# A change to a kernel

A Trainium2 kernel in raw Bass. Each change is traced through the code before it is run; then its result is given, and at the end why.

## The inputs

From the reference program:

~~~python
D_MODEL = 1024
BATCH = 1
SEQ = 2048
DEPTH = 1
DEC_BATCH = 8
DEC_SEQ = 8
PAST_LEN = 4096
PAGE_SIZE = 128
N_HEADS = 8
HEAD_DIM = 64
N_KV_HEADS = 2
ATTN_WIDTH = N_HEADS * HEAD_DIM
KV_WIDTH = N_KV_HEADS * HEAD_DIM
IDX_HEADS = 8
IDX_DIM = 64
IDX_ROPE_DIM = 32
TOPK_MAX = 256
CONV_CH = D_MODEL - ATTN_WIDTH
CONV_W = 31
D_FF = 2816
FFN_CONV_W = 3
PLE_DIM = 256
ROPE_THETA = 10000.0
EPS = 1e-6
Q_BLOCK = 128
NEG = -1e30
IN_Q = ATTN_WIDTH
IN_K = IN_Q + KV_WIDTH
IN_V = IN_K + KV_WIDTH
IN_QI = IN_V + IDX_HEADS * IDX_DIM
IN_KI = IN_QI + IDX_DIM
IN_WI = IN_KI + IDX_HEADS
D_IN = IN_WI + 2 * CONV_CH
kernel_name = 'hymba_dsa_conformer_convffn_step'
~~~

The reference program's inputs, by name, type and shape:

~~~text
x_prompt: float32 [1, 2048, 1024]
x_sample: float32 [8, 8, 1024]
p_prompt: float32 [1, 1, 2048, 256]
p_sample: float32 [1, 8, 8, 256]
cache_k: float32 [1, 320, 128, 2, 64]
cache_v: float32 [1, 320, 128, 2, 64]
cache_idx_k: float32 [1, 320, 128, 64]
state_conv: float32 [1, 8, 30, 512]
state_ffn_conv: float32 [1, 8, 2, 5632]
page_table: int32 [8, 32]
g_mix: float32 [1, 1024]
w_in: float32 [1, 1024, 2376]
g_idx_k: float32 [1, 64]
b_idx_k: float32 [1, 64]
w_dw: float32 [1, 31, 512]
b_dw: float32 [1, 512]
g_conv_ln: float32 [1, 512]
b_conv_ln: float32 [1, 512]
w_out: float32 [1, 1024, 1024]
g_ffn: float32 [1, 1024]
w_up: float32 [1, 1024, 5632]
w_ffn_conv: float32 [1, 3, 5632]
b_ffn_conv: float32 [1, 5632]
w_down: float32 [1, 2816, 1024]
g_ple: float32 [1, 1024]
w_ple_gate: float32 [1, 1024, 1024]
w_ple: float32 [1, 256, 1024]
g_final: float32 [1024]
~~~

## The kernel

This version passes the check below. Parts that the changes do not touch are left out, as marked.

~~~python
from contextlib import ExitStack
import numpy as np
import concourse.bass as bass
from concourse import mybir
F32 = mybir.dt.float32
BF16 = mybir.dt.bfloat16
I32 = mybir.dt.int32
I16 = mybir.dt.int16
ALU = mybir.AluOpType
ACT = mybir.ActivationFunctionType
AX_X = mybir.AxisListType.X
P = 128
D = 1024
KT_D = D // P
SEQ = 2048
DEC_B = 8
DEC_T = 8
NS = DEC_B * DEC_T
PAST = 4096
PAGE = 128
N_PAGES = PAST // PAGE
# ... lines 22 to 24 left out
CONV_W = 31
D_FF = 2816
FT = D_FF // P
PLE = 256
TILE = 512
# ... lines 30 to 36 left out
IN_PAIRS = 9
OUT_PAIRS = KT_D // 2
UP_PAIRS = FT
# ... lines 40 to 43 left out
class Counts:
    def __init__(self, eng):
        self.eng, self.n, self.loops = eng, {}, []
    def now(self, sem, off=0):
        v = self.n.get(sem.name, 0) + off
        for i, per in self.loops:
            if sem.name in per:
                v = i * per[sem.name] + v
        return v
    def next(self, sem, k=1):
        self.n[sem.name] = self.n.get(sem.name, 0) + k
        return self.now(sem)
class Turns:
    def __init__(self, counts, turns, per):
        self.c, self.turns, self.per = counts, turns, {s.name: k for s, k in per.items()}
    def __enter__(self):
        self.ctx = self.c.eng.Fori(0, self.turns)
        i = self.ctx.__enter__()
        self.start = dict(self.c.n)
        self.c.loops.append((i, self.per))
        return i
    def __exit__(self, kind, exc, tb):
        self.c.loops.pop()
        if kind is None:
            for s in set(self.c.n) | set(self.per):
                grown = self.c.n.get(s, 0) - self.start.get(s, 0)
                assert grown == self.per.get(s, 0), (s, grown, self.per.get(s, 0))
                self.c.n[s] = self.start.get(s, 0) + grown * self.turns
        return self.ctx.__exit__(kind, exc, tb)
def build(nc, a, out):
    ctx = ExitStack()
    with ctx:
        def sb(name, shape, dt=F32):
            return ctx.enter_context(nc.sbuf_tensor(name, shape, dt))
        def sem(name):
            return ctx.enter_context(nc.semaphore(name))
        H = sb("residual", [P, KT_D, TILE])
        RING = sb("weight_ring", [P, 2, 2048])
        ROPE = sb("rope_tables", [P, 4, TILE])
        GLU = sb("glu", [P, 4 * (CONV_W - 1 + TILE)])
        SQ = sb("squares", [P, 2, TILE])
# ... lines 85 to 93 left out
        CARS = sb("ffn_carry_sample", [P, 2 * FT, DEC_B * 2])
# ... lines 95 to 101 left out
        WV = sb("w_v_wi", [P, KT_D, P + HEADS])
        WPLE = sb("w_ple", [P, 2, D])
        GAIN = sb("gains", [P, 4, KT_D])
        IDXLN = sb("idx_ln", [P, 2])
        DWW = sb("dw_w", [P, 4, CONV_W])
        DWB = sb("dw_b", [P, 3, 4])
# ... lines 108 to 113 left out
        COUNT = sb("count", [P, 1])
# ... lines 115 to 118 left out
        PTAB = sb("page_table", [1, DEC_B * N_PAGES], I32)
# ... lines 120 to 134 left out
        XC = view(0, [KT_D, TILE])
        XN = view(4096, [KT_D, TILE])
# ... lines 137 to 151 left out
        XCs = view(0, [KT_D, NS])
        XNs = view(512, [KT_D, NS])
# ... lines 154 to 159 left out
        KIS = view(L0, [4, PAST])
# ... lines 161 to 164 left out
        VB = view(L0 + 8192, [2, N_PAGES * P])
# ... lines 166 to 171 left out
        QB = view(S0 + ES + 2592, [DEC_B, 64])
# ... lines 173 to 175 left out
        UBs = view(U0 + FT * TILE, [2 * DEC_B * (DEC_T + 2)])
        TCs = view(U0 + FT * TILE + 1028, [2, NS])
        SLs = view(U0 + FT * TILE + 2052, [NS])
        PS = ctx.enter_context(nc.psum_tensor("ps", [P, 8, 512], F32))
        PP = [PS[:, b, :] for b in range(4)]
        AUX = PS[:, 4, :]
        NRM = PS[:, 5, :]
        TOK = PS[:, 6, :]
# ... lines 184 to 190 stand in the diff
        sq_full = sem("square_ready")
        sq_free = sem("square_slot_free")
        rs_full = sem("std_ready")
        xn_full = sem("normed_ready")
        raw_full = sem("raw_ready")
# ... lines 196 to 198 left out
        var_in = sem("idx_key_squared")
        kin_full = sem("idx_key_normed")
        rope_done = sem("rope_done")
        sig_full = sem("glu_sigmoid_ready")
        glu_done = sem("glu_ready")
# ... lines 204 to 209 stand in the diff
        tok_full = sem("token_major_ready")
        tok_used = sem("token_major_copied")
        pair_free = sem("pair_banks_free")
        up_in = sem("up_rows_ready")
        up_conv = sem("up_convolved")
# ... lines 215 to 218 left out
        gate_done = sem("gate_added")
        y_full = sem("y_ready")
# ... lines 221 to 242 left out
        ki_full = sem("idx_pages_loaded")
# ... lines 244 to 252 left out
        got = {name: nc.dram_tensor("gathered_" + name, [DEC_B * N_PAGES, rows, PAGE], F32, kind="Internal").ap()
               for name, rows in (("idx", HD), ("k", P), ("v", PAGE))}
        BLOCKS = SEQ // P
        QUARTER = DEC_B * N_PAGES // N_TILES
        S_READ_PROMPT = sum((b // 4 + 1) * HEADS for b in range(BLOCKS) if (b + 1) * P > TOPK)
        MM_P, MM_O, MM_UP, MM_DOWN, MM_GATE = 18, 8, 2 * FT, 2 * KT_D, KT_D
        MM_TILE = MM_P + MM_O + MM_UP + MM_DOWN + MM_GATE
        PF_TILE = OUT_PAIRS + UP_PAIRS + KT_D
        class Tile:
            def __init__(self, g):
# ... lines 263 to 265 left out
                self.t = DEC_T if s else TILE
                self.b = DEC_B if s else 1
                self.c0 = g * TILE
                self.cols = slice(self.c0, self.c0 + self.n)
                self.m = NS if s else P
# ... lines 271 to 276 stand in the diff
                self.q = Qs if s else Q
                self.qi = QIs if s else QI
                self.kt = KTs if s else KT[:, self.cols]
                self.kit = KITs if s else KIT[:, self.cols]
                self.af = AFs if s else AF
# ... lines 282 to 284 left out
            def glu(self, j):
                w = self.b * (CONV_W - 1 + self.t)
                return GLU[:, j * w:(j + 1) * w].rearrange("p (b t) -> p b t", b=self.b)
# ... lines 288 to 295 left out
        def _(sp):
            n = Counts(sp)
            item = [0]
            def fetch(src, width, uses):
                s = item[0] % 2
                if n.loops or item[0] >= 2:
                    sp.wait_ge(mm_done, n.now(mm_done))
                n.next(mm_done, uses)
                item[0] += 1
                sp.dma_start(RING[:, s, 0:width], src).then_inc(w_full[s], 16)
            def stream(src, first, count, width, uses, before):
                start = item[0]
                if start == 0:
                    fetch(src[first], width, 0)
                    fetch(src[first + 1], width, uses)
                    first, count = first + 2, count - 2
                elif before != uses:
                    fetch(src[first], width, before)
                    fetch(src[first + 1], width, uses)
                    first, count = first + 2, count - 2
                base = item[0]
                with Turns(n, count // 2, {mm_done: 2 * uses}) as i:
                    for s in range(2):
                        fetch(src[i * 2 + (first + s), :, :], width, uses)
                item[0] = base + 2 * (count // 2)
                if count % 2:
                    fetch(src[first + count - 1], width, uses)
            def pages(dst, src, first, done):
                sp.dma_start(dst.rearrange("p (g k) -> p g k", k=PAGE),
# ... lines 325 to 336 stand in the diff
                            sp.wait_ge(nf_full, BLOCKS + 1)
                        else:
                            sp.wait_ge(s_read, S_READ_PROMPT + 36 + 9 * bp)
                        for b in range(2):
                            pages(KB[:, b, :], got["k"], (2 * bp + b) * N_PAGES, k_full)
                        if bp:
                            sp.wait_ge(o_used, BLOCKS + 1 + bp)
                        for b in range(2):
                            pages(VB[:, b, :], got["v"], (2 * bp + b) * N_PAGES, v_full)
                stream(a["w_pairs"], IN_PAIRS, OUT_PAIRS + UP_PAIRS, 2048, 2, 2)
                stream(a["w_down"], 0, DOWN_HALVES, HALF_FT * P, 1, 2)
                stream(a["w_pairs"], IN_PAIRS + OUT_PAIRS + UP_PAIRS, GATE_PAIRS, 2048, 2, 1)
        @block.gpsimd
        def _(pl):
            n = Counts(pl)
            for dst, name in ((MM, "mats"), (NDIAG, "ndiag"), (SELB, "selb"), (CM, "cm"), (CMS, "cms"),
                              (WV, "w_vwi"), (WPLE, "w_ple"), (GAIN, "gain"), (IDXLN, "idxln"), (DWW, "dww"),
                              (DWB, "dwb"), (FCW, "fcw"), (BITS, "bits")):
                pl.dma_start(dst[:], a[name]).then_inc(c_full, 16)
            pl.dma_start(PTAB[:, :], a["page_table"]).then_inc(pt_load, 16)
            pl.memset(EPSC[:, :], EPS)
            pl.memset(TINY[:, :], 0.0)
            pl.memset(GLU[:, :], 0.0)
# ... lines 360 to 366 stand in the diff
            for t in tiles:
                g, cols = t.g, t.cols
                if t.sample:
                    for j in range(4):
                        pl.dma_start(t.glu(j)[:, :, 0:CONV_W - 1], a["conv_st"][:, j, :, :]).then_inc(rest_full, 16)
                    pl.dma_start(CARS[:, :, :], a["ffn_st"]).then_inc(rest_full, 16)
                else:
                    pl.wait_ge(pt_load, 16)
                    with pl.Fori(g * QUARTER, (g + 1) * QUARTER) as i:
                        page = pl.value_load(PTAB[0:1, bass.ds(i, 1)], min_val=0, max_val=a["idx_t"].shape[0] - 1)
                        for name in ("idx", "k", "v"):
                            pl.dma_start(got[name][bass.ds(i, 1), :, :], a[name + "_t"][bass.ds(page, 1), :, :])\
                                .then_inc(gathered, 16)
                pl.wait_ge(rope_done, 10 * g + 2)
                pl.dma_start(out["k"][:, cols], t.kt).then_inc(io_out, 16)
                pl.dma_start(out["ki"][:, cols], t.kit[0:64, :]).then_inc(io_out, 16)
                stored += 32
                pl.wait_ge(tok_used, 4 * g + t.blocks)
                if t.sample:
                    pl.dma_start(out["v"][cols, :], Vs[0:NS, 0, :]).then_inc(io_out, 16)
                else:
                    pl.dma_start(out["v"][cols, :].rearrange("(b p) n -> p b n", p=P),
                                 V[:, 4 * g:4 * g + 4, :]).then_inc(io_out, 16)
                stored += 16
                if g >= N_TILES - 1:
                    pl.wait_ge(glu_done, 4 * g + 4)
                    for j in range(4):
                        dst = out["conv_s"][:, j, :, :] if t.sample else out["conv_p"][:, j:j + 1, :]
                        pl.dma_start(dst, t.glu(j)[:, :, t.t:t.t + CONV_W - 1]).then_inc(io_out, 16)
                        stored += 16
# ... lines 397 to 405 stand in the diff
                    stored += 16
                if t.sample:
                    pl.dma_start(out["ffn_s"], CARS[:, :, :]).then_inc(io_out, 16)
                    stored += 16
                pl.wait_ge(y_out, 16 * (g + 1))
                pl.wait_ge(io_out, stored)
                pl.sem_inc(tile_done, 1)
        @block.tensor
        def _(pe):
# ... lines 415 to 418 left out
            def sum_squares(t, matrix, count):
                for k in range(count):
                    pe.wait_ge(sq_full, n.next(sq_full))
                    mm(NRM[:, 0:t.n], mat[matrix], SQ[:, sqs[0] % 2, 0:t.n], start=k == 0, stop=k == count - 1)\
# ... lines 423 to 429 left out
            def pair(t, banks, src, normed=False):
                s = weights()
                w = RING[:, s, :].rearrange("p (m k n) -> p m k n", m=2, k=KT_D)
                for m in range(2):
                    for k in range(KT_D):
                        if normed and m == 0:
                            pe.wait_ge(xn_full, n.next(xn_full))
                        ins = mm(banks[m][:, 0:t.n], w[:, m, k, :], src[:, k, 0:t.n], start=k == 0,
                                 stop=k == KT_D - 1)
                    ins.then_inc(mm_done, 1)
            def to_aux(t, ready, matrix, src):
                pe.wait_ge(ready, n.next(ready))
                pe.wait_ge(aux_free, n.next(aux_free))
                mm(AUXB[aux[0] % 2][:, 0:t.n], mat[matrix], src, start=True, stop=True).then_inc(aux_full, 1)
                aux[0] += 1
            def in_proj(t):
# ... lines 446 to 457 left out
                for j in range(4):
                    if j >= 2:
                        pe.wait_ge(glu_done, 4 * t.g + j - 1)
# ... lines 461 to 464 left out
                for b in range(t.blocks):
                    if toks[0]:
                        pe.wait_ge(tok_used, toks[0])
                    for k in range(KT_D):
                        ins = mm(TOK[0:t.m, 0:P + HEADS], t.xn[:, k, b * P:b * P + t.m], WV[:, k, :],
                                 start=k == 0, stop=k == KT_D - 1)
                    ins.then_inc(tok_full, 1)
                    toks[0] += 1
            def conv(t):
# ... lines 474 to 480 stand in the diff
                tap(0, 0, start=True)
                with Turns(n, CONV_W // 2 - 1, {dg_full: 2}) as i:
                    tap(i * 2 + 1, 1)
                    tap(i * 2 + 2, 0)
                tap(CONV_W - 2, 1)
                tap(CONV_W - 1, 0, stop=True)
            def conv_norm(t):
                if n.n.get(s_read.name):
                    pe.wait_ge(s_read, n.now(s_read))
                pe.wait_ge(conv_out, 4 * (t.g + 1))
                pe.wait_ge(aux_free, n.next(aux_free))
                for j in range(4):
                    ins = mm(AUXB[aux[0] % 2][:, 0:t.n], mat["mean512"], t.xc[:, 4 + j, 0:t.n], start=j == 0,
# ... lines 494 to 498 left out
            def attention(t):
# ... lines 500 to 502 left out
                def index():
                    pe.wait_ge(qs_full, n.next(qs_full))
                    for h in range(HEADS):
                        r = slice(64 * (h % 2), 64 * (h % 2) + 64)
                        for c in range(nch):
                            u = h * nch + c
                            if u >= 4:
                                pe.wait_ge(s_read, n.now(s_read, u - 3))
# ... lines 511 to 513 left out
                def scores(h):
                    j, kv = h // 2, h % 2
                    r = slice(64 * kv, 64 * kv + 64)
                    if h == 0:
                        pe.wait_ge(nf_full, n.next(nf_full))
                        pe.wait_ge(qh_full, n.next(qh_full))
                        if n.loops or n.now(s_read):
                            pe.wait_ge(s_read, n.now(s_read))
                        if n.loops or n.now(s_exp):
                            pe.wait_ge(s_exp, n.now(s_exp))
                    if h >= depth:
                        pe.wait_ge(s_exp, n.now(s_exp, h - depth + 1))
# ... lines 526 to 530 left out
                def values(h):
                    j, kv = h // 2, h % 2
                    pe.wait_ge(s_exp, n.now(s_exp, h + 1))
                    if h == 0:
                        pe.wait_ge(o_used, n.now(o_used, 1))
                    O = PP[2][64 * kv:64 * kv + 64, j * P:(j + 1) * P]
                    def turn(c):
                        pe.wait_ge(pt_full, n.now(pt_full, h * nch + c + 1))
# ... lines 539 to 544 left out
                    for c in range(nch):
# ... lines 546 to 548 left out
                        pe.wait_ge(pt_full, n.now(pt_full, u + 3))
# ... lines 550 to 570 left out
                if t.selects[0]:
                    index()
                    conv(t)
                    conv_norm(t)
                    with Turns(n, 3, {qs_full: 1, qh_full: 1, s_read: units, nf_full: 1, s_exp: HEADS, sum_full: 1,
                                      pt_full: units, o_used: 1}):
                        pe.wait_ge(s_read, n.now(s_read))
                        pe.wait_ge(s_exp, n.now(s_exp))
                        index()
                        heads()
                else:
                    conv(t)
                    conv_norm(t)
                    for i in range(3):
                        if t.selects[i + 1]:
                            pe.wait_ge(s_exp, n.now(s_exp))
                            if n.now(s_read):
                                pe.wait_ge(s_read, n.now(s_read))
# ... lines 589 to 591 left out
                pe.wait_ge(o_used, n.now(o_used, 1))
            def sample_attention(t):
# ... lines 594 to 596 left out
                pe.wait_ge(ki_full, 16 * DEC_B)
# ... lines 598 to 614 left out
                conv(t)
                conv_norm(t)
                pe.wait_ge(nf_full, BLOCKS + 1)
                for bp in range(4):
# ... lines 619 to 633 left out
                    for c in range(9):
# ... lines 635 to 641 left out
                        pe.wait_ge(pt_full, n.now(pt_full, 2))
# ... lines 643 to 650 left out
            def pairs(t, src, count, normed=False):
                pe.wait_ge(pair_free, n.now(pair_free, 2))
                base = item[0]
                if normed:
                    for p in range(2):
                        pe.wait_ge(pair_free, n.next(pair_free))
                        pair(t, PP[2 * p:2 * p + 2], src, p == 0)
                with Turns(n, count // 2 - (1 if normed else 0), {pair_free: 2, w_full[0]: 16, w_full[1]: 16}):
                    for p in range(2):
                        pe.wait_ge(pair_free, n.next(pair_free))
                        pair(t, PP[2 * p:2 * p + 2], src)
                item[0] = base + count
            def down(t):
                pe.wait_ge(pair_free, n.now(pair_free, 2))
                pe.wait_ge(up_act, 1 + UP_PAIRS * (t.g + 1))
                base = item[0]
                with Turns(n, KT_D // 2, {pair_free: 2, w_full[0]: 32, w_full[1]: 32}):
                    for m in range(2):
                        pe.wait_ge(pair_free, n.next(pair_free))
                        for half in range(2):
                            s = weights()
                            for k in range(HALF_FT):
                                ins = mm(PP[m][:, 0:t.n], RING[:, s, k * P:(k + 1) * P],
                                         t.af[:, half * HALF_FT + k, 0:t.n], start=half == 0 and k == 0,
                                         stop=half == 1 and k == HALF_FT - 1)
                            ins.then_inc(mm_done, 1)
                item[0] = base + DOWN_HALVES
            def gate(t):
                pe.wait_ge(pair_free, n.now(pair_free, 2))
                for j in range(GATE_PAIRS):
                    if j >= 2:
                        pe.wait_ge(gate_done, 8 * t.g + 2 * j - 2)
# ... lines 683 to 692 left out
            for t in tiles:
                sum_squares(t, "ones", KT_D)
# ... lines 695 to 700 left out
                pairs(t, t.xc, OUT_PAIRS)
                sum_squares(t, "ones", KT_D)
                pairs(t, t.xn, UP_PAIRS, True)
                down(t)
                sum_squares(t, "ones", KT_D)
                gate(t)
                sum_squares(t, "ones", KT_D)
        @block.scalar
        def _(ac):
# ... lines 710 to 713 left out
            ac.sem_inc(pair_free, 2)
            ac.sem_inc(dg_used, 2)
            ac.sem_inc(o_used, 1)
            ac.sem_inc(up_act, 1)
            ac.sem_inc(pt_full, 2)
            ac.sem_inc(sq_free, 2)
# ... lines 720 to 737 stand in the diff
                g, w = t.g, t.n
                for m in range(2):
                    ac.wait_ge(mm_done, t.mm0 + 1 + m)
                    A.copy(RAW[:, m, 0:w], PP[m][:, 0:w]).then_inc(raw_full, 1)
                ac.wait_ge(cen_full, g + 1)
# ... lines 743 to 751 left out
                for j in range(4):
# ... lines 753 to 755 left out
                    else:
                        ac.wait_ge(glu_done, 4 * g + j - 1)
# ... lines 758 to 762 left out
                    at = 0 if t.sample else 4 * g + b
                    A.mul(WI[0:t.m, at, :], TOK[0:t.m, P:P + HEADS], WI_SCALE)
                    A.copy(Vs[0:NS, 0, :] if t.sample else V[:, at, :], TOK[0:t.m, 0:P]).then_inc(tok_used, 1)
            def conv(t):
                ac.wait_ge(glu_done, 4 * (t.g + 1))
# ... lines 768 to 774 stand in the diff
                with Turns(n, CONV_W // 2, {dg_used: 2}) as i:
# ... lines 776 to 787 stand in the diff
                    ac.wait_ge(cn_full, n.next(cn_full))
                    A.activation(t.xc[:, 4 + j, 0:w], t.xc[:, 4 + j, 0:w], ACT.Silu, bias=DWB[:, 2, j:j + 1],
                                 scale=DWB[:, 1, j:j + 1]).then_inc(cs_full, 1)
            def attention(t):
                nch = t.nch
                units = nch * HEADS
                def index(i):
                    A.copy(QS[:, 1, :, :], QI[:, :, bass.ds(i * P, P)]).then_inc(qs_full, 1)
# ... lines 796 to 805 left out
                def heads(i):
                    A.copy(QS[:, 0, :, :], Q[:, :, bass.ds(i * P, P)]).then_inc(qh_full, 1)
# ... lines 808 to 819 left out
                if t.selects[0]:
                    index(0)
                    conv(t)
                    conv_norm(t)
                    with Turns(n, 3, {s_full: units + HEADS, r_used: units, m_full: HEADS, tr_full: units,
# ... lines 825 to 827 left out
                else:
                    conv(t)
# ... lines 830 to 835 left out
            def sample_attention(t):
                ac.wait_ge(zero_full, 1)
                ac.wait_ge(rope_done, 10 * (t.g + 1))
                for s in range(4):
                    for half in range(2):
                        b = s + 4 * half
                        for h in range(2):
                            A.copy(QZ[64 * half:64 * half + 64, :, s, 64 * h + 8 * b:64 * h + 8 * b + 8],
# ... lines 844 to 847 left out
                for kv in range(2):
                    for j in range(4):
                        at = 32 * kv + 8 * j
                        last = A.copy(QB[64 * kv:64 * kv + 64, :, at:at + 8],
                                      Qs[64 * kv:64 * kv + 64, j, :].rearrange("p (b t) -> p b t", b=DEC_B))
# ... lines 853 to 860 left out
                conv(t)
                conv_norm(t)
                for bp in range(4):
# ... lines 864 to 876 left out
                    ac.wait_ge(pt_used, n.now(pt_used, 2))
                    for b in range(2):
                        for kv in range(2):
                            r = slice(64 * kv, 64 * kv + 64)
# ... lines 881 to 884 left out
            def up(t):
                car = CARS if t.sample else CAR
                A.preload_act_table(ACT.Silu)
                with Turns(n, UP_PAIRS // 2, {up_act: 2, up_conv: 2, act_step: 4}) as i:
                    for p in range(2):
                        ac.wait_ge(up_act, n.next(up_act))
                        for m in range(2):
                            f = i * 4 + (2 * p + m)
                            ac.wait_ge(mm_done, f + (t.mm0 + MM_P + MM_O + 1))
                            src = t.seqs(PP[2 * p + m][:, 0:t.n])
                            state = car[:, bass.ds(f, 1), :].rearrange("p o (b t) -> p (o b) t", b=t.b)
                            A.copy(t.ub(m)[:, :, 0:2], state).then_inc(act_step, 1)
                            A.copy(t.ub(m)[:, :, 2:2 + t.t], src)
                            A.activation(t.tc[:, m, 0:t.n], PP[2 * p + m][:, 0:t.n], ACT.Identity,
                                         bias=FCW[:, bass.ds(f, 1), 3], scale=FCW[:, bass.ds(f, 1), 2])\
# ... lines 900 to 902 left out
                            ins = A.copy(state, src[:, :, t.t - 2:t.t])
                            if m:
                                ins.then_inc(pair_free, 1)
                        ac.wait_ge(up_conv, n.next(up_conv))
                        A.activation(t.sl[:, 0:t.n], t.tc[:, 0, 0:t.n], ACT.Silu).then_inc(up_silu, 1)
            def gate(t):
                for k in range(KT_D):
                    ac.wait_ge(mm_done, t.mm0 + MM_TILE - MM_GATE + k + 1)
                    if k >= 2:
                        ac.wait_ge(gate_done, 8 * t.g + k - 1)
                    A.activation(SG[:, k % 2, 0:t.n], PS[:, 4 * (k // 2 % 2) + k % 2, 0:t.n], ACT.Sigmoid)\
                        .then_inc(gate_sig, 1)
            ac.wait_ge(init_done, 1)
            ac.wait_ge(c_full, 16 * 13)
            inputs = 0
# ... lines 918 to 936 stand in the diff
            aux, ropes = [0], [0]
            W = nc.vector
            AUXB = [PS[:, 4, :], PS[:, 7, :]]
            ve.sem_inc(aux_free, 2)
            ve.sem_inc(r_used, 2)
            ve.sem_inc(pt_used, 2)
# ... lines 943 to 946 left out
                ve.wait_ge(rs_full, n.next(rs_full))
                step(W.reciprocal(RS[:, 0:t.n], RS[:, 0:t.n]))
            def norm(t, which):
                rstd(t)
                for k in range(KT_D):
# ... lines 952 to 960 stand in the diff
                return AUXB[(aux[0] - 1) % 2]
            def rope(t, raw, table, dst):
                w = t.n
                if ropes[0]:
                    ve.wait_ge(rope_done, ropes[0])
                ropes[0] += 1
                W.tensor_tensor(T1[:, 0:w], raw, ROPE[:, table, 0:w], ALU.mult)
                S = next_aux()
                W.tensor_tensor(T2[:, 0:w], S[:, 0:w], ROPE[:, table + 1, 0:w], ALU.mult).then_inc(aux_free, 1)
                n.next(aux_free)
                ve.wait_ge(aux_free, n.now(aux_free, 2))
                W.tensor_tensor(dst, T1[:, 0:w], T2[:, 0:w], ALU.add).then_inc(rope_done, 1)
            def in_proj(t):
                g, w = t.g, t.n
                if t.sample or g:
                    if not t.sample:
                        W.tensor_copy(GLU.rearrange("p (j t) -> p j t", j=4)[:, :, 0:CONV_W - 1],
                                      GLU.rearrange("p (j t) -> p j t", j=4)[:, :, TILE:TILE + CONV_W - 1])
# ... lines 979 to 989 left out
                ve.wait_ge(aux_free, n.now(aux_free, 2))
                W.tensor_tensor(RAW[:, 1, 0:w], RAW[:, 1, 0:w], RS[:, 0:w], ALU.mult).then_inc(aux_free, 1)
                n.next(aux_free)
                ve.wait_ge(aux_free, n.now(aux_free, 2))
                W.tensor_scalar(RAW[:, 1, 0:w], RAW[:, 1, 0:w], IDXLN[:, 0:1], IDXLN[:, 1:2], ALU.mult, ALU.add)\
# ... lines 995 to 1000 left out
                        dst = (t.q if p <= 2 else t.qi)[:, 2 * ((p - 1) % 2) + m, 0:w]
                        rope(t, RAW[:, m, 0:w], 0 if p <= 2 else 2, dst)
                for j in range(4):
                    ve.wait_ge(sig_full, n.next(sig_full))
# ... lines 1005 to 1010 stand in the diff
                for j in range(4):
                    W.tensor_tensor(t.xc[:, 4 + j, 0:w], t.xc[:, 4 + j, 0:w], S[:, 0:w], ALU.subtract)\
                        .then_inc(cc_full, 1)
                ve.wait_ge(rs_full, n.next(rs_full))
                W.reciprocal(RS[:, 0:w], RS[:, 0:w]).then_inc(aux_free, 1)
                n.next(aux_free)
                ve.wait_ge(aux_free, n.now(aux_free, 2))
                for j in range(4):
                    W.tensor_tensor(t.xc[:, 4 + j, 0:w], t.xc[:, 4 + j, 0:w], RS[:, 0:w], ALU.mult)\
                        .then_inc(cn_full, 1)
            def accumulate(first, S, relu, weight, lag):
                ve.wait_ge(s_read, n.next(s_read))
                n.next(r_used)
                if first:
                    W.tensor_scalar(S, relu, weight, None, ALU.mult).then_inc(r_used, 1)
                else:
                    W.scalar_tensor_tensor(out=S, in0=relu, scalar=weight, in1=S, op0=ALU.mult, op1=ALU.add)\
# ... lines 1028 to 1030 left out
            def mask_scores(S, mask, last):
                ve.wait_ge(r_used, n.now(r_used, 2))
                e = S.shape[-1]
                W.tensor_tensor(S[:, e - last:e], S[:, e - last:e], mask, ALU.add).then_inc(dve_step, 1)
                n.next(dve_step)
            def find_bits(S, junk, first, count):
# ... lines 1037 to 1040 left out
                for k in range(first, first + count):
                    ve.wait_ge(dve_step, n.now(dve_step))
                    W.tensor_scalar(NEXT[0:r, :], TRY[0:r, :], BITS[0:r, k + 1:k + 2], None, ALU.bitwise_xor)
                    step(W.tensor_scalar(junk, S, TRY[0:r, :].bitcast(F32), 0.0, ALU.is_ge, ALU.add,
                                         accum_out=COUNT[0:r, :]))
                    step(W.tensor_scalar(DROP[0:r, :], COUNT[0:r, :], TOPK - 0.5, -1.0, ALU.is_lt, ALU.mult))
# ... lines 1047 to 1050 left out
            def not_selected(S, mask, last, nf, junk, rank):
                r, e = S.shape[0], S.shape[-1]
                threshold = TRY[0:r, :].bitcast(F32)
                ve.wait_ge(dve_step, n.now(dve_step))
                W.tensor_scalar(nf, S, threshold, None, ALU.is_equal)
                step(W.tensor_scalar(junk, S, threshold, 0.0, ALU.is_gt, ALU.add, accum_out=COUNT[0:r, :]))
                step(W.tensor_tensor_scan(rank, nf, nf, COUNT[0:r, :], ALU.add, ALU.max))
                step(W.scalar_tensor_tensor(out=nf, in0=rank, scalar=TOPK + 0.5, in1=nf, op0=ALU.is_gt,
                                            op1=ALU.mult))
# ... lines 1060 to 1064 left out
            def attention(t):
# ... lines 1066 to 1069 left out
                def mask(i):
                    return CM[:, bass.ds(i, 1), :].rearrange("p o n -> p (o n)")
                def index(i):
                    for u in range(units):
                        c = u % nch
                        wcol = WI[:, bass.ds(i + 4 * t.g, 1), u // nch]
                        accumulate(u < nch, SC[:, c * TILE:(c + 1) * TILE], R[:, u % 2, :], wcol, nch)
                    mask_scores(S, mask(i), TILE)
                def heads(i, select):
# ... lines 1079 to 1089 left out
                    elif i is not last_block:
                        not_causal(mask(i + 1), NF[:, 0:t.e])
                    ve.wait_ge(inv_out, n.next(inv_out))
                    W.tensor_tensor(XC[:, 0:4, bass.ds(i * P, P)], PP[2].rearrange("p (j q) -> p j q", j=4),
                                    T3[:, :].rearrange("p (j q) -> p j q", j=4), ALU.mult).then_inc(o_used, 1)
                def turn(i, select):
                    if select:
                        n.next(s_full, units)
                        index(i + 1)
                    heads(i, select)
                if t.selects[0]:
# ... lines 1101 to 1112 stand in the diff
                        turn(i, t.selects[i + 1])
                heads(last_block, False)
            def sample_attention(t):
                ve.wait_ge(qz_full, 1)
                for u in range(36):
# ... lines 1118 to 1120 left out
                ve.wait_ge(r_used, n.now(r_used, 2))
                ve.engine_nop().then_inc(sc_full, 1)
                ve.wait_ge(hi_full, 1)
                step(W.tensor_tensor(SCs[0:NS, :], SCs[0:NS, :], HI[0:NS, :], ALU.add))
# ... lines 1125 to 1128 left out
                for bp in range(4):
# ... lines 1130 to 1133 left out
                    W.tensor_scalar(SAs, SAs, RINV[:, 0:1], None, ALU.mult).then_inc(p_full, 1)
            def add_to_residual(t, count, mm_off, uses, bank):
                with Turns(n, count // 2, {}) as i:
                    for p in range(2):
                        for m in range(2):
                            k = i * 4 + (2 * p + m)
                            ve.wait_ge(mm_done, k + (t.mm0 + mm_off + 1))
                            h = H[:, bass.ds(k, 1), 0:t.n].rearrange("p o n -> p (o n)")
                            ins = W.tensor_tensor(h, h, PP[2 * p + m][:, 0:t.n], ALU.add)
                        ins.then_inc(pair_free, 1)
            def add_down(t):
                with Turns(n, KT_D // 2, {}) as i:
                    for m in range(2):
                        k = i * 2 + m
                        ve.wait_ge(mm_done, i * 4 + (t.mm0 + MM_P + MM_O + MM_UP + 2 * m + 2))
                        h = H[:, bass.ds(k, 1), 0:t.n].rearrange("p o n -> p (o n)")
                        W.tensor_tensor(h, h, PP[m][:, 0:t.n], ALU.add).then_inc(pair_free, 1)
            def up(t):
                w = t.n
                with Turns(n, UP_PAIRS, {up_in: 2, dve_step: 2, up_silu: 1}) as f:
                    for m in range(2):
# ... lines 1155 to 1157 left out
                        step(W.scalar_tensor_tensor(out=tc, in0=t.ub(m)[:, :, 1:1 + t.t],
                                                    scalar=FCW[:, bass.ds(k, 1), 1], in1=tc, op0=ALU.mult,
                                                    op1=ALU.add))
                        ins = W.scalar_tensor_tensor(out=tc, in0=t.ub(m)[:, :, 0:t.t],
                                                     scalar=FCW[:, bass.ds(k, 1), 0], in1=tc, op0=ALU.mult,
                                                     op1=ALU.add)
                    ins.then_inc(up_conv, 1)
                    ve.wait_ge(up_silu, n.next(up_silu))
                    W.tensor_tensor(t.af[:, bass.ds(f, 1), 0:w].rearrange("p o n -> p (o n)"), t.sl[:, 0:w],
                                    t.tc[:, 1, 0:w], ALU.mult).then_inc(up_act, 1)
            def gate(t):
                w = t.n
                for k in range(KT_D):
# ... lines 1171 to 1173 left out
                    if k >= 2:
                        ve.wait_ge(gate_done, 8 * t.g + k - 1)
                    prod = (T1, T2)[k % 2][:, 0:w]
                    step(W.tensor_tensor(prod, SG[:, k % 2, 0:w], PS[:, 4 * (k // 2 % 2) + 2 + k % 2, 0:w],
                                         ALU.mult))
                    W.tensor_tensor(H[:, k, 0:w], H[:, k, 0:w], prod, ALU.add).then_inc(gate_done, 1)
            ve.wait_ge(init_done, 1)
            ve.wait_ge(c_full, 16 * 13)
            for t in tiles:
# ... lines 1183 to 1185 left out
                norm(t, 0)
# ... lines 1187 to 1189 left out
                else:
                    attention(t)
                add_to_residual(t, OUT_PAIRS, MM_P, 1, 0)
                norm(t, 1)
                up(t)
# ... lines 1195 to 1201 stand in the diff
    def table(width):
        half = width // 2
        inv = np.power(np.float32(THETA), -np.arange(half, dtype=np.float32) / np.float32(half)).astype(np.float32)
        ang = pos[None, :] * inv[d % half][:, None]
        turned = (d < width)[:, None]
        sign = np.where(d < half, np.float32(-1), np.float32(1))[:, None]
# ... lines 1208 to 1212 left out
    for k, width in ((1, HD), (2, HD // 2)):
        half = width // 2
        partner = np.where(d < half, np.arange(P) + half, np.where(d < width, np.arange(P) - half, np.arange(P)))
# ... lines 1216 to 1232 left out
def layout(x):
# ... lines 1234 to 1239 left out
    def pairs(w, cols):
        v = w[:, cols.reshape(-1)].reshape(w.shape[0] // P, P, -1, 2, P)
# ... lines 1242 to 1245 left out
    cols = [512 + np.arange(P), np.concatenate([o_ki + ar, o_ki + ar])]
    cols += [np.concatenate([64 * j + ar, 64 * (j + 4) + ar]) for j in range(4)]
    cols += [o_qi + P * j + np.arange(P) for j in range(4)]
    for j in range(4):
        cols += [o_cu + P * j + np.arange(P), o_cu + CONV_CH + P * j + np.arange(P)]
# ... lines 1251 to 1253 left out
    w_pairs = np.concatenate([pairs(w_in, np.stack(cols)), pairs(w_out[out_rows], np.arange(D)),
                              pairs(w_up, upc), pairs(x["w_ple_gate"][0], np.arange(D))])
    wd = w_down.reshape(2, HALF_FT, P, KT_D, P).transpose(3, 0, 2, 1, 4).reshape(DOWN_HALVES, P, HALF_FT * P)
    vwi = w_in[:, np.concatenate([o_v + np.arange(P), o_wi + np.arange(8)])].reshape(KT_D, P, P + 8)
# ... lines 1258 to 1263 left out
    d = {
        "x_t": tokens(x["x_prompt"], x["x_sample"]),
        "p_t": tokens(x["p_prompt"][0], x["p_sample"][0]),
        "w_pairs": w_pairs, "w_down": wd,
# ... lines 1268 to 1271 left out
        "dww": x["w_dw"][0].reshape(CONV_W, 4, P).transpose(2, 1, 0),
        "dwb": np.stack([feat(x["b_dw"][0]), feat(x["g_conv_ln"][0]), feat(x["b_conv_ln"][0])], 1),
        "fcw": fcw,
        "conv_st": x["state_conv"][0].reshape(DEC_B, CONV_W - 1, 4, P).transpose(3, 2, 0, 1),
        "ffn_st": unpair(st).transpose(0, 3, 1, 2).reshape(P, 2 * FT, DEC_B * 2),
# ... lines 1277 to 1283 left out
OUTS = {"y": (P, KT_D, ALL), "k": (P, ALL), "ki": (HD, ALL), "v": (ALL, P), "conv_p": (P, 4, CONV_W - 1),
        "conv_s": (P, 4, DEC_B, CONV_W - 1), "ffn_p": (P, 2 * FT, 2), "ffn_s": (P, 2 * FT, DEC_B * 2)}
def kernel(**inputs):
# ... lines 1287 to 1305 left out
    got = (y[:SEQ].reshape(1, SEQ, D), y[SEQ:].reshape(DEC_B, DEC_T, D),
           k[:SEQ].reshape(1, 1, SEQ, 2, HD), v[:SEQ].reshape(1, 1, SEQ, 2, HD), ki[:SEQ].reshape(1, 1, SEQ, HD),
           r["conv_p"].transpose(2, 1, 0).reshape(1, 1, CONV_W - 1, CONV_CH), ffn(r["ffn_p"], 1),
           k[SEQ:].reshape(1, DEC_B, DEC_T, 2, HD), v[SEQ:].reshape(1, DEC_B, DEC_T, 2, HD),
           ki[SEQ:].reshape(1, DEC_B, DEC_T, HD),
           r["conv_s"].transpose(2, 3, 1, 0).reshape(1, DEC_B, CONV_W - 1, CONV_CH), ffn(r["ffn_s"], DEC_B))
    return tuple(np.ascontiguousarray(o) for o in got)
~~~

## The check

Each version is built for the chip and then run in the instruction-level simulator with its race detector on. The run must end, and the outputs must be finite and agree with the reference within bounds. A version can fail by a data race, a semaphore race, a deadlock, NaN or inf, wrong values, a read of memory that it has not written, or a refusal by the build. The simulator fills memory that was never written with NaN and refuses most reads of bytes that still belong to an earlier tile.

## Change 1, to the kernel above

~~~diff
--- before.py
+++ after.py
@@ -184,7 +184,7 @@
         S4 = PS[:, 4:8, :].rearrange("p b n -> p (b n)")
         init_done = sem("init_done")
         c_full = sem("consts_loaded")
-        x_full = sem("tile_x_loaded")
+        x_full = [sem("tile_x_loaded_0"), sem("tile_x_loaded_1")]
         rest_full = sem("tile_tables_loaded")
         w_full = [sem("weights_loaded_0"), sem("weights_loaded_1")]
         mm_done = sem("weight_tile_multiplied")
@@ -204,6 +204,7 @@
         dg_full = sem("tap_diagonals_ready")
         dg_used = sem("tap_multiplied")
         conv_out = sem("conv_copied")
+        conv_step = sem("conv_tap_added")
         cc_full = sem("conv_centred")
         cn_full = sem("conv_scaled")
         cs_full = sem("conv_output_ready")
@@ -271,6 +272,7 @@
                 self.blocks = self.n // self.m
                 self.nch = g + 1
                 self.e = self.nch * TILE
+                self.pe_conv = {0: 2, 1: 3}.get(g, 4)
                 self.selects = [(g * 4 + i + 1) * P > TOPK for i in range(4)]
                 self.xn = XNs if s else XN
                 self.xc = XCs if s else XC
@@ -325,12 +327,17 @@
                              src[first:first + N_PAGES, :, :].rearrange("g d k -> d g k")).then_inc(done, 16)
             for t in tiles:
                 if t.sample:
+                    fetch(a["w_pairs"][0], 2048, 2)
+                    fetch(a["w_pairs"][1], 2048, 2)
                     sp.wait_ge(gathered, 16 * 3 * DEC_B * N_PAGES)
                     sp.wait_ge(tile_done, N_TILES)
-                    for half in range(2):
-                        for s in range(4):
-                            pages(KIS[64 * half:64 * half + 64, s, :], got["idx"], (4 * half + s) * N_PAGES, ki_full)
-                stream(a["w_pairs"], 0, IN_PAIRS, 2048, 2, 2)
+                    for b in range(DEC_B):
+                        half, s = divmod(b, 4)
+                        pages(KIS[64 * half:64 * half + 64, s, :], got["idx"], b * N_PAGES, ki_full)
+                        if b + 2 < IN_PAIRS:
+                            fetch(a["w_pairs"][b + 2], 2048, 2)
+                else:
+                    stream(a["w_pairs"], 0, IN_PAIRS, 2048, 2, 2)
                 if t.sample:
                     for bp in range(4):
                         if bp == 0:
@@ -360,7 +367,11 @@
             pl.memset(CAR[:, :, :], 0.0).then_inc(init_done, 1)
             stored = 0
             def load(t):
-                pl.dma_start(H[:, :, 0:t.n], a["x_t"][:, :, t.cols]).then_inc(x_full, 16)
+                for half in range(2):
+                    k = slice(half * KT_D // 2, (half + 1) * KT_D // 2)
+                    if t.g:
+                        pl.wait_ge(y_full, KT_D * (t.g - 1) + k.stop)
+                    pl.dma_start(H[:, k, 0:t.n], a["x_t"][:, k, t.cols]).then_inc(x_full[half], 16)
                 pl.dma_start(ROPE[:, :, 0:t.n], a["rope"][:, :, t.cols]).then_inc(rest_full, 16)
                 pl.dma_start(PLEIN[:, :, 0:t.n], a["p_t"][:, :, t.cols]).then_inc(rest_full, 16)
             load(tiles[0])
@@ -397,9 +408,9 @@
                 if t.sample:
                     pl.memset(QZ[:, :, :, :], 0.0)
                     pl.memset(QB[:, :, :], 0.0).then_inc(zero_full, 1)
-                pl.wait_ge(y_full, g + 1)
                 if not t.sample:
                     load(tiles[g + 1])
+                pl.wait_ge(y_full, KT_D * (g + 1))
                 pl.dma_start(out["y"][:, :, cols], t.xn[:, :, 0:t.n]).then_inc(y_out, 16)
                 if g == N_TILES - 1:
                     pl.dma_start(out["ffn_p"], CAR[:, :, :]).then_inc(io_out, 16)
@@ -474,7 +485,7 @@
                 pe.wait_ge(glu_done, 4 * (t.g + 1))
                 def tap(k, slot, start=False, stop=False):
                     pe.wait_ge(dg_full, n.next(dg_full))
-                    for j in range(4):
+                    for j in range(t.pe_conv):
                         ins = mm(t.seqs(PP[j][:, 0:t.n]), DG[:, slot, j, :], t.glu(j)[:, :, bass.ds(k, t.t)],
                                  start=start, stop=stop)
                     ins.then_inc(dg_used, 1)
@@ -720,18 +731,17 @@
             def step(ins):
                 ins.then_inc(act_step, 1)
                 ac.wait_ge(act_step, n.next(act_step))
-            def squares(t, src, count, ready=None, value=None):
+            def squares(t, src, count, ready):
                 for k in range(count):
-                    if ready is not None:
-                        ac.wait_ge(ready, value(k) if value else n.next(ready))
+                    ac.wait_ge(*ready(k))
                     ac.wait_ge(sq_free, n.next(sq_free))
                     A.activation(SQ[:, sqs[0] % 2, 0:t.n], src[:, k, 0:t.n], ACT.Square).then_inc(sq_full, 1)
                     sqs[0] += 1
             def std(t, src, scale):
                 A.activation(RS[:, 0:t.n], src[:, 0:t.n], ACT.Sqrt, bias=EPSC[:, 0:1], scale=scale)\
                     .then_inc(rs_full, 1)
-            def norm(t, ready=None, value=None):
-                squares(t, H, KT_D, ready, value)
+            def norm(t, ready):
+                squares(t, H, KT_D, ready)
                 ac.wait_ge(sq_free, n.now(sq_free, 2))
                 std(t, NRM, 1.0 / D)
             def in_proj(t):
@@ -768,7 +778,7 @@
                 def tap(k, slot):
                     ac.wait_ge(dg_used, n.next(dg_used))
                     A.copy(TINY[:, 4 + slot:5 + slot], TINY[:, 2:3])
-                    for j in range(4):
+                    for j in range(t.pe_conv):
                         ins = A.mul(DG[:, slot, j, :], mat["ident"], DWW[:, j, bass.ds(k, 1)])
                     ins.then_inc(dg_full, 1)
                 tap(0, 0)
@@ -776,12 +786,12 @@
                     tap(i * 2 + 1, 1)
                     tap(i * 2 + 2, 0)
                 ac.wait_ge(dg_used, n.now(dg_used, 2))
-                for j in range(4):
+                for j in range(t.pe_conv):
                     A.activation(t.xc[:, 4 + j, 0:t.n], PP[j][:, 0:t.n], ACT.Identity, bias=DWB[:, 0, j:j + 1],
                                  scale=1.0).then_inc(conv_out, 1)
             def conv_norm(t):
                 w = t.n
-                squares(t, t.xc[:, 4:8, :], 4, cc_full)
+                squares(t, t.xc[:, 4:8, :], 4, lambda k: (cc_full, 4 * t.g + k + 1))
                 ac.wait_ge(sq_free, n.now(sq_free, 2))
                 std(t, NRM, 1.0)
                 for j in range(4):
@@ -918,19 +928,18 @@
             for t in tiles:
                 g = t.g
                 inputs += 16 * (7 if t.sample else 2)
-                ac.wait_ge(x_full, 16 * (g + 1))
-                norm(t)
+                norm(t, lambda k: (x_full[2 * k // KT_D], 16 * (g + 1)))
                 ac.wait_ge(rest_full, inputs)
                 in_proj(t)
                 if t.sample:
                     sample_attention(t)
                 else:
                     attention(t)
-                norm(t, pair_free, lambda k: 2 + PF_TILE * g + k // 2 + 1)
+                norm(t, lambda k: (pair_free, 2 + PF_TILE * g + k // 2 + 1))
                 up(t)
-                norm(t, pair_free, lambda k: 2 + PF_TILE * g + OUT_PAIRS + UP_PAIRS + k + 1)
+                norm(t, lambda k: (pair_free, 2 + PF_TILE * g + OUT_PAIRS + UP_PAIRS + k + 1))
                 gate(t)
-                norm(t, gate_done, lambda k: 8 * g + k + 1)
+                norm(t, lambda k: (gate_done, 8 * g + k + 1))
         @block.vector
         def _(ve):
             n = Counts(ve)
@@ -952,9 +961,7 @@
                     ins = W.scalar_tensor_tensor(out=t.xn[:, k, 0:t.n], in0=H[:, k, 0:t.n],
                                                  scalar=GAIN[:, which, k:k + 1], in1=RS[:, 0:t.n], op0=ALU.mult,
                                                  op1=ALU.mult)
-                    if which < 3:
-                        ins.then_inc(xn_full, 1)
-                return ins
+                    ins.then_inc(xn_full if which < 3 else y_full, 1)
             def next_aux():
                 ve.wait_ge(aux_full, n.next(aux_full))
                 aux[0] += 1
@@ -1005,6 +1012,21 @@
                     ve.wait_ge(mm_done, t.mm0 + 10 + 2 * j + 1)
                     W.tensor_tensor(t.glu(j)[:, :, CONV_W - 1:], t.seqs(PP[2 * ((j + 1) % 2)][:, 0:w]),
                                     t.seqs(SG[:, j % 2, 0:w]), ALU.mult).then_inc(glu_done, 1)
+            def conv(t):
+                mine = range(t.pe_conv, 4)
+                ve.wait_ge(glu_done, 4 * (t.g + 1))
+                for j in mine:
+                    W.tensor_scalar(t.xc[:, 4 + j, :], t.glu(j)[:, 0, 0:TILE], DWW[:, j, 0:1], DWB[:, 0, j:j + 1],
+                                    ALU.mult, ALU.add).then_inc(conv_step, 1)
+                n.next(conv_step, len(mine))
+                with Turns(n, CONV_W - 1, {conv_step: len(mine)}) as tap:
+                    for j in mine:
+                        ve.wait_ge(conv_step, n.next(conv_step) + (-len(mine)))
+                        W.scalar_tensor_tensor(out=t.xc[:, 4 + j, :], in0=t.glu(j)[:, 0, bass.ds(tap + 1, TILE)],
+                                               scalar=DWW[:, j, bass.ds(tap + 1, 1)], in1=t.xc[:, 4 + j, :],
+                                               op0=ALU.mult, op1=ALU.add).then_inc(conv_step, 1)
+                ve.wait_ge(conv_step, n.now(conv_step))
+                ve.sem_inc(conv_out, len(mine))
             def conv_norm(t):
                 w = t.n
                 S = next_aux()
@@ -1101,12 +1123,15 @@
                     index(0)
                     find_bits(S, junk, 0, TRIES)
                     not_selected(S, mask(0), TILE, NF[:, 0:t.e], junk, RANK[:, 0:t.e])
+                    if t.pe_conv < 4:
+                        conv(t)
                     conv_norm(t)
                     n.next(s_full, units)
                     with Turns(n, 3, {s_read: units, r_used: units, dve_step: SELECT_STEPS + 1,
                                       s_full: units + HEADS, s_exp: HEADS, inv_out: 1}) as i:
                         turn(i, True)
                 else:
+                    conv(t)
                     conv_norm(t)
                     not_causal(mask(0), NF[:, 0:t.e])
                     for i in range(3):
@@ -1195,7 +1220,7 @@
                 add_down(t)
                 norm(t, 2)
                 gate(t)
-                norm(t, 3).then_inc(y_full, 1)
+                norm(t, 3)
 def constants():
     pos = np.concatenate([np.arange(SEQ), np.tile(PAST + np.arange(DEC_T), DEC_B)]).astype(np.float32)
     d = np.arange(P) % HD
~~~

### Trace

1. Hunks in order.
 - `x_full` becomes two semaphores. `conv_step` is new.
 - `pe_conv` is 2 for g=0, 3 for g=1, else 4 (the sample tile, g=4, included).
 - SP, sample tile: the first two weight fetches go ahead of the `gathered`/`tile_done` waits, and the other seven are interleaved with eight idx page loads into KIS.
 - Pool `load`: H is loaded in two halves, each after a `y_full` count. The y store waits for `KT_D * (g + 1)`.
 - PE `tap`, ACT `tap` and the ACT PSUM copy run over `pe_conv` banks and DG blocks.
 - ACT `squares`/`norm` take a lambda. `cc_full` gets an explicit count.
 - Vector `norm` increments `y_full` per k.
 - Vector `conv` is new: it reads GLU, DWW and DWB, writes `xc[:, 4+j]`, and increments `conv_step` and `conv_out`.
 - It is called in both branches of `attention`.

2. SP counts. `fetch` waits on the uses of items up to two back, and `next` adds the uses of the previous item. The gate stream ends with uses 2, and the old sample stream had before == uses == 2. The new calls all pass 2. Items: 2 before the waits, then b=0..6 gives `b + 2` = 2..8, and b=7 gives 9, which is not below `IN_PAIRS` = 9. That makes nine fetches of pairs 0..8, with the same slot parity and counts as before. The following stream starts with the same `item[0]` and before=2.

3. Does the interleaving deadlock? Fetch of pair 2 waits until sample pair 0 is multiplied. That needs PE `in_proj`, which needs xn and raw/RoPE progress, while `ki_full` is first awaited in `sample_attention`, after `in_proj`. Page loads are not needed for weights to drain. No cycle in the printed lines.

4. Does fetching early let the sample tile overwrite something tile 3 still stores? Pair 0 can now multiply before `tile_done` reaches 4. PE only writes PSUM. ACT's `in_proj` starts after `ac.wait_ge(rest_full, inputs)`, and inputs counts seven sample DMAs. Five of them (`conv_st` four times, `ffn_st`) are issued by Pool only after tile 3's `pl.wait_ge(y_out, ...)`, `pl.wait_ge(io_out, stored)` and `tile_done`. Vector's work there follows `raw_full`. So SBUF writes of in_proj remain behind the stores. Page writes into KIS still follow `sp.wait_ge(tile_done, N_TILES)`. RING slots are covered by `mm_done`. The early PE writes to PP follow `xn_full` of the new tile, which Vector gives after finishing tile 3's PP reads.

5. H halves. For t.g = g+1 the waits are 8g+4 and 8g+8. Slices are 0:4 and 4:8. Vector's `norm(t, 3)` increments `y_full` at each k after reading `H[:, k]` and writing `xn[:, k]`; so 8g+4 means chunks 0..3 are read. ACT's squares of the same H came before `rs_full`, which Vector awaited before any increment. ROPE and PLEIN loads follow the second wait, as late as before. Tile 0 has no wait and no earlier reader.

6. Can the next tile's ACT work run over RS, NRM or SQ while Vector is still in k=4..7 of the last norm? Squares 0..3 of tile g+1 may run once `x_full[0]` is 16(g+2), since `2 * k // KT_D` is 0 for k=0..3 and 1 for k=4..7. They write SQ under `sq_free`. PE then starts NRM, whose last reader, ACT's `std`, is ordered by `rs_full`, then `y_full`, then the x DMA. RS is written only by the next `std`, after `x_full[1]`, whose DMA follows 8g+8, so all Vector reads of RS are over. This closes. The write to XN by the next `norm(t, 0)` against the y store depends on the left-out lines 1183 to 1185; the old order also issued the next load before the y store, so that exposure is not introduced here.

7. Each half has its own semaphore, so the Trainium skill's DMA page warning about two in-flight DMAs sharing one count does not arise for x. Tile g+1's increments of each come only after ACT passed its tile-g wait, through `y_full`. Values are 16, 32, ..., 80. The y store's 8(g+1) is already met by the load's second wait; at g=4 it is the only wait, for 40, and five norms give 40.

8. `squares` in `conv_norm`: `cc_full` gives 4 per tile, so waits are 4g+1..4g+4, sample 17..20, matching the former running count. The other norms have the same numbers. `return ins` is gone, and the only printed user of the return value was the replaced last call.

9. PE and ACT conv. Tile 0 uses PP[0], PP[1] and DG blocks 0, 1; each tap still gives one `dg_full` and one `dg_used`. Block 2 of DG is first read in tile 1 and block 3 in tile 2, each after ACT's `A.mul` of that tap. No read of unwritten DG. The ACT copy gives 2, 3 or 4 increments; Vector adds 2, 1 or 0. PE waits `4 * (t.g + 1)`: 4 at tile 0 needs both engines' full share, as does 8 at tile 1. Neither engine can reach the next tile's increments early, since those need `glu_done` of that tile.

10. Vector conv counts, tile 0, mine = {2, 3}. The two tensor_scalar ops raise `conv_step` to 2; n is 2. In the loop, j=2: next gives 2i+3, less 2 is 2i+1. j=3: 2i+4-2 = 2i+2. At i=0 the waits are 1 and 2, exactly the initial op for each j; at i=15 they are 31 and 32, the previous tap's writes; at i=29, 59 and 60. Growth is 2, equal to per, so the assertion holds. After exit n = 2+60 = 62 and the wait for 62 holds before `sem_inc(conv_out, 2)`. Tile 1, mine = {3}: n = 63, loop waits i+63 (63..92), final 93. The read-after-write the Vector page warns about is covered by each wait. The sequencer-only increment is safe because a completion wait stands before it.

11. Operands. A GLU row for one j is 30+512 = 542 wide; `bass.ds(tap + 1, TILE)` spans 1..512 up to 30..541, so it stays inside. Rows 0:TILE pair with weight 0, the same tap pairing as PE's `bass.ds(k, t.t)` with `DWW[:, j, k]`. Bias is `DWB[:, 0, j]`, as in ACT's copy. All operands are F32 in SBUF on 128 partitions; the scalars are [P,1] of one dtype. The carry columns in tile 0 are the memset zeros, in tile 1 Vector's own copy.

12. Who else touches `xc[:, 4+j]`? In tile 0, `selects[0]` is 128 > 256, false, so the else branch calls conv at once after `glu_done` 4. In tile 1 it follows `not_selected`. Tile 0's PE reads of XC ended before Vector's residual adds, which waited on `mm_done`. Could junk or RANK alias those words? Their views are left out, but ACT already writes `xc[:, 4:8]` unordered with `find_bits`. PE reads xc in `conv_norm` after `conv_out`, and Vector subtracts only after `next_aux`.

13. Does tile 1 cycle? PE does index, conv, then waits `conv_out` 8. Vector needs `s_read` for index(0), already fed by PE and ACT, then its own waits. ACT needs `dg_used` from PE, then `cc_full` after Vector. No ring. For tiles 2 and 3 `pe_conv < 4` is false and Vector skips conv, with ACT giving all four. The sample path adds none. The else branch is reached only by tile 0.

14. PSUM in tile 0: PP[2] and PP[3] are idle in conv. Their last readers, the GLU product and sigmoid, are ordered by `glu_done` 4(g+1), which PE awaits before conv.

15. Nothing found fails. The riskiest new access is the early overwrite of H with the next tile's first squares while the last norm is running; the line that closes it is `pl.wait_ge(y_full, KT_D * (t.g - 1) + k.stop)` together with per-half `x_full`. The running sum in Vector's conv is closed by `n.next(conv_step) + (-len(mine))`. The remaining risk lies in left-out lines. The forecast is a pass.

Verdict before the run: it passes the check (chance of passing: 88 in 100).

### Result

The version passed the check.

## Why change 1 passed

A near version failed with a semaphore race:

~~~text
SemaphoreRace: Activation (I-8243) waits for semaphore $102 tile_x_loaded >= 16, which can be met by Pool (I-646) (incremented it to 16) and also by Pool (I-647) (incremented it to 32): on hardware the wait may pass after either.
~~~

From that version to this one (the hunks that bear on the fault; 2 others are left out):

~~~diff
--- before.py
+++ after.py
@@ -185,5 +185,5 @@
         init_done = sem("init_done")
         c_full = sem("consts_loaded")
-        x_full = sem("tile_x_loaded")
+        x_full = [sem("tile_x_loaded_0"), sem("tile_x_loaded_1")]
         rest_full = sem("tile_tables_loaded")
         w_full = [sem("weights_loaded_0"), sem("weights_loaded_1")]
@@ -372,5 +372,5 @@
                     if t.g:
                         pl.wait_ge(y_full, KT_D * (t.g - 1) + k.stop)
-                    pl.dma_start(H[:, k, 0:t.n], a["x_t"][:, k, t.cols]).then_inc(x_full, 16)
+                    pl.dma_start(H[:, k, 0:t.n], a["x_t"][:, k, t.cols]).then_inc(x_full[half], 16)
                 pl.dma_start(ROPE[:, :, 0:t.n], a["rope"][:, :, t.cols]).then_inc(rest_full, 16)
                 pl.dma_start(PLEIN[:, :, 0:t.n], a["p_t"][:, :, t.cols]).then_inc(rest_full, 16)
@@ -732,8 +732,7 @@
                 ins.then_inc(act_step, 1)
                 ac.wait_ge(act_step, n.next(act_step))
-            def squares(t, src, count, ready=None, value=None):
+            def squares(t, src, count, ready):
                 for k in range(count):
-                    if ready is not None:
-                        ac.wait_ge(ready, value(k) if value else n.next(ready))
+                    ac.wait_ge(*ready(k))
                     ac.wait_ge(sq_free, n.next(sq_free))
                     A.activation(SQ[:, sqs[0] % 2, 0:t.n], src[:, k, 0:t.n], ACT.Square).then_inc(sq_full, 1)
@@ -742,6 +741,6 @@
                 A.activation(RS[:, 0:t.n], src[:, 0:t.n], ACT.Sqrt, bias=EPSC[:, 0:1], scale=scale)\
                     .then_inc(rs_full, 1)
-            def norm(t, ready=None, value=None):
-                squares(t, H, KT_D, ready, value)
+            def norm(t, ready):
+                squares(t, H, KT_D, ready)
                 ac.wait_ge(sq_free, n.now(sq_free, 2))
                 std(t, NRM, 1.0 / D)
@@ -930,5 +929,5 @@
                 g = t.g
                 inputs += 16 * (7 if t.sample else 2)
-                norm(t, x_full, lambda k: 32 * g + 16 * (k // (KT_D // 2) + 1))
+                norm(t, lambda k: (x_full[2 * k // KT_D], 16 * (g + 1)))
                 ac.wait_ge(rest_full, inputs)
                 in_proj(t)
~~~

The change splits the load of `H` into two DMAs. Pool issues the second behind only `pl.wait_ge(y_full, KT_D * (t.g - 1) + k.stop)`, and in tile 0 behind nothing, so both can be in flight together.

In the near version both halves incremented one `x_full`, and ACT waited for `32 * g + 16 * (k // (KT_D // 2) + 1)`, that is 16 for k = 0..3 of tile 0. The message names this wait, `tile_x_loaded >= 16`, and two Pool increments, I-646 to 16 and I-647 to 32. The increments of the two DMAs are not ordered, so 16 does not show that the first half has landed.

The rule is in the message, and the Trainium skill's DMA page gives the chip's reason: each engine posts its own +1, so two DMAs in flight on one semaphore can fill each other's count.

In this version `.then_inc(x_full[half], 16)` gives each half its own semaphore, and `norm(t, lambda k: (x_full[2 * k // KT_D], 16 * (g + 1)))` waits for 16 * (g + 1) on index 0 for k = 0..3 and on index 1 for k = 4..7. The next increment of either follows `y_full` of the same tile, hence ACT's wait. The kernel before the change had one x DMA per tile, so its single semaphore was enough.

The trace in hindsight. The forecast was right, and step 7 decided it: each half has its own semaphore, and the next increment follows ACT's wait through `y_full`.

Of the SBUF writes of ACT and Vector, step 4 speaks only of those of `in_proj`. Vector's new-tile `norm(t, 0)` writes `xn` before `in_proj`; step 6 takes up that write and leaves it to left-out lines. The pass settles that doubt in the simulator only.

Step 12 guessed over the left-out views of junk and RANK; the pass shows no race there. Steps 10 and 11 recount correctly: 62 and 93 at the end, slices up to 541 of 542.

Step 15 ranked the split load first, and that is where the near version failed.

To carry over. When one DMA is split into two that can be in flight together and the consumer waits for a partial count, check that each part increments its own semaphore and that its next increment is ordered after the consumer's wait or after the increments which that wait counted.
